# A change to a kernel

A Trainium2 kernel in raw Bass for eight cores. Each change is traced through the code before it is run; then its result is given, and at the end why.

## The inputs

From the reference program:

~~~python
D_MODEL = 1024
BATCH = 8
SEQ = 2048
DEPTH = 1
DEC_BATCH = 128
DEC_SEQ = 8
PAST_LEN = 16384
MIX_WIDTH = D_MODEL
A_WIDTH = MIX_WIDTH // 2
B_WIDTH = MIX_WIDTH - A_WIDTH
H_A = 4
DK_A = A_WIDTH // H_A
DV_A = A_WIDTH // H_A
H_B = 4
DK_B = B_WIDTH // H_B
DV_B = B_WIDTH // H_B
IN_WIDTH = 4 * A_WIDTH + 4 * B_WIDTH
D_FF = 2816
CONV_W = 3
CHUNK = 64
ROPE_BASE = 10000.0
EPS = 1e-6
F32 = jnp.float32
def setup_inputs(seed: int = 0) -> dict:
    key = jax.random.key(seed)
    ks = jax.random.split(key, 20)
    nrm = jax.random.normal
    return {
        "x_prompt": nrm(ks[0], (BATCH, SEQ, D_MODEL), F32),
        "x_sample": nrm(ks[1], (DEC_BATCH, DEC_SEQ, D_MODEL), F32),
        "state_hgrn": 0.3 * nrm(ks[2], (DEPTH, DEC_BATCH, H_A, DK_A, DV_A), F32),
        "state_ret": 0.3 * nrm(ks[3], (DEPTH, DEC_BATCH, H_B, DK_B, DV_B), F32),
        "state_conv": nrm(ks[4], (DEPTH, DEC_BATCH, CONV_W - 1, 2 * D_FF), F32),
        "w_norm1": 1.0 + 0.02 * nrm(ks[5], (DEPTH, D_MODEL), F32),
        "w_in": nrm(ks[6], (DEPTH, D_MODEL, IN_WIDTH), F32) * D_MODEL ** -0.5,
        "hgrn_lb": 0.1 * nrm(ks[7], (DEPTH + 1, A_WIDTH), F32),
        "hgrn_norm_w": 1.0 + 0.02 * nrm(ks[8], (DEPTH, DV_A), F32),
        "ret_norm_w": 1.0 + 0.02 * nrm(ks[9], (DEPTH, DV_B), F32),
        "w_out": nrm(ks[10], (DEPTH, MIX_WIDTH, D_MODEL), F32) * MIX_WIDTH ** -0.5,
        "w_norm2": 1.0 + 0.02 * nrm(ks[11], (DEPTH, D_MODEL), F32),
        "w_ffn_in": nrm(ks[12], (DEPTH, D_MODEL, 2 * D_FF), F32) * D_MODEL ** -0.5,
        "conv_w": nrm(ks[13], (DEPTH, CONV_W, 2 * D_FF), F32) * CONV_W ** -0.5,
        "conv_b": 0.02 * nrm(ks[14], (DEPTH, 2 * D_FF), F32),
        "w_ffn_out": nrm(ks[15], (DEPTH, D_FF, D_MODEL), F32) * D_FF ** -0.5,
        "w_norm_f": 1.0 + 0.02 * nrm(ks[16], (D_MODEL,), F32),
    }
~~~

## The kernel

This version passes the check below. Parts that the changes do not touch are left out, as marked.

~~~python
import contextlib
import numpy as np
import ml_dtypes
import concourse.bass as bass
import concourse.mybir as mybir
from concourse.bass_utils import run_bass_kernel_spmd
F32 = mybir.dt.float32
BF16 = mybir.dt.bfloat16
AF = mybir.ActivationFunctionType
ALU = mybir.AluOpType
AX = mybir.AxisListType
EPS = 1e-6
NT = 17
# ... lines 14 to 28 left out
class Own:
    def __init__(self, sem):
        self.sem, self.n = sem, 0
    def mark(self, ins):
        ins.then_inc(self.sem, 1)
        self.n += 1
        return self.n
def build_program():
# ... lines 37 to 41 left out
    x_d = din("x", [NT * 128, 1024])
# ... lines 43 to 52 left out
    wnf_d = din("wnf", [128, 1024])
    rope_d = din("rope", [NT, 128, 192])
    cbf_d = din("cbf", [128, 388], BF16)
    idf_d = din("idf", [128, 128])
    y_d = dout("y", [NT * 128, 1024])
# ... lines 58 to 62 left out
    x1_d = nc.dram_tensor("x1s", [NT, 128, 1024], F32).ap()
# ... lines 64 to 66 left out
    X = [mem.alloc("X", [128, 1024], F32) for _ in range(4)]
# ... lines 68 to 72 left out
    st = mem.alloc("st", [128, 16], F32)
# ... lines 74 to 81 left out
    S = nc.alloc_sbuf_tensor_at("S", [128, 8, 128], F32, offset=s_off)
    wnf = nc.alloc_sbuf_tensor_at("wnf", [128, 1024], F32, offset=s_off)
# ... lines 84 to 109 left out
    actT = mem.alloc("actT", [128, 22, 512], BF16)
# ... lines 111 to 141 left out
    Wfo = mem.alloc("Wfo", [128, 22, 1024], BF16)
    mem.off = max(r2_end, mem.off)
    xj = mem.alloc("xj", [128, 1024], BF16)
# ... lines 145 to 170 left out
    PS = nc.alloc_psum_tensor("ps", [128, 4096], F32)
    PSb16 = PS[:].bitcast(BF16)
    def bank(i):
        return PS[:, i * 512:(i + 1) * 512]
# ... lines 175 to 242 left out
    def dbank(ti, hf):
        return S0 + (2 * ti + hf) % 3
    XS2 = (2, 3, 0)
    with contextlib.ExitStack() as stack:
        def sem(name):
            return stack.enter_context(nc.semaphore(name))
# ... lines 249 to 252 left out
        l_wout, l_wnf = sem("l_wout"), sem("l_wnf")
        l_wfi = [sem("l_wfi%d" % i) for i in range(10)]
        l_wfo = [sem("l_wfo%d" % i) for i in range(6)]
        l_sin, o_sin = [sem("l_sin%d" % i) for i in range(2)], [sem("o_sin%d" % i) for i in range(2)]
        l_sc, o_sc = [sem("l_sc%d" % i) for i in range(2)], [sem("o_sc%d" % i) for i in range(2)]
        o_x1 = [sem("o_x1_%d" % i) for i in range(4)]
        o_h2, l_h2, o_s, o_nc = sem("o_h2"), sem("l_h2"), sem("o_s"), sem("o_nc")
        l_r = [sem("l_r%d" % i) for i in range(3)]
        o_y = [sem("o_y%d" % i) for i in range(3)]
        own_a, own_d, own_p = sem("own_a"), sem("own_d"), sem("own_p")
        p_init, d_cst, a_cst = sem("p_init"), sem("d_cst"), sem("a_cst")
        a_sq, p_rs, a_xn, t_xn, d_hT = sem("a_sq"), sem("p_rs"), sem("a_xn"), sem("t_xn"), sem("d_hT")
        t_f, t_q, t_rk, t_va, t_vb, t_ga, t_gb = (sem("t_f"), sem("t_q"), sem("t_rk"), sem("t_va"), sem("t_vb"),
                                                  sem("t_ga"), sem("t_gb"))
        a_th, a_ff, a_kk, d_qT, d_kT, d_rope, p_rp = (sem("a_th"), sem("a_ff"), sem("a_kk"), sem("d_qT"), sem("d_kT"),
                                                      sem("d_rope"), sem("p_rp"))
        t_kT, t_qk, a_ktok, a_qk = sem("t_kT"), sem("t_qk"), sem("a_ktok"), sem("a_qk")
        a_va, a_vb, a_ga, a_gb = sem("a_va"), sem("a_vb"), sem("a_ga"), sem("a_gb")
        t_rq, t_q32, d_q32 = sem("t_rq"), sem("t_q32"), sem("d_q32")
        t_sc, d_scm = sem("t_sc"), sem("d_scm")
        t_o, t_u, d_S, p_S, p_Sb = sem("t_o"), sem("t_u"), sem("d_S"), sem("p_S"), sem("p_Sb")
        d_sm = sem("d_sm")
        a_osq, d_mv, p_mv, p_nm, a_on, d_og = (sem("a_osq"), sem("d_mv"), sem("p_mv"), sem("p_nm"), sem("a_on"),
                                               sem("d_og"))
        t_og, a_ogT, t_y, d_x1 = sem("t_og"), sem("a_ogT"), sem("t_y"), sem("d_x1")
        a_sq2, p_rs2, a_xn2, t_xn2, d_h2 = sem("a_sq2"), sem("p_rs2"), sem("a_xn2"), sem("t_xn2"), sem("d_h2")
        p_sinb, d_qz, d_vb, t_so, a_so, t_us, d_us, p_sn, a_sn = (
            sem("p_sinb"), sem("d_qz"), sem("d_vb"), sem("t_so"), sem("a_so"), sem("t_us"), sem("d_us"), sem("p_sn"),
            sem("a_sn"))
        t_up, a_cv, a_cy, d_cv, p_cv, a_sgl, p_act = (sem("t_up"), sem("a_cv"), sem("a_cy"), sem("d_cv"), sem("p_cv"),
                                                      sem("a_sgl"), sem("p_act"))
# ... lines 284 to 289 stand in the diff
            def load_x(i):
                e.dma_start(out=X[i % 4][:], in_=x_d[tile_of(i % 17) * 128:tile_of(i % 17) * 128 + 128, :]
                            ).then_inc(l_x[i % 4], 16)
            def load_rope(i):
                e.dma_start(out=rope[i % 3][:].rearrange("p a c -> p (a c)"), in_=rope_d[tile_of(i)]
                            ).then_inc(l_rope[i % 3], 16)
            def load_sin(u):
                if u >= 2:
                    e.wait_ge(o_sin[u % 2], 16 * (u // 2))
                c = 1024 * (u % 2)
                e.dma_start(out=Sin[u % 2][:].rearrange("p j v -> p (j v)"), in_=ss_d[u // 2, :, c:c + 1024]
                            ).then_inc(l_sin[u % 2], 16)
            def store_sin(u):
                c = 1024 * (u % 2)
                e.wait_ge(p_sn, u + 1)
                e.dma_start(out=nss_d[u // 2, :, c:c + 1024], in_=Sin[u % 2][:].rearrange("p j v -> p (j v)")
                            ).then_inc(o_sin[u % 2], 16)
            n_x1 = [0] * 4
            def store_x1(k):
                e.wait_ge(d_x1, k + 1)
                e.dma_start(out=x1_d[k], in_=X[xslot(k)][:]).then_inc(o_x1[xslot(k)], 16)
                n_x1[xslot(k)] += 1
            def store_h2(k):
                if 4 <= k < 16:
                    e.wait_ge(d_h2, k + 1)
                    e.dma_start(out=h2_d[k], in_=h2st[:].rearrange("p k t -> p (k t)")).then_inc(o_h2, 16)
            load_x(0)
            e.dma_start(out=small[:], in_=small_d).then_inc(l_small, 16)
            e.dma_start(out=cbf[:], in_=cbf_d).then_inc(l_cbf, 16)
            load_x(1)
            load_x(2)
# ... lines 321 to 363 left out
            e.dma_start(out=wnf[:], in_=wnf_d).then_inc(l_wnf, 16)
# ... lines 365 to 371 left out
                e.dma_start(out=ncs_d[:, q * 128:(q + 1) * 128], in_=scR[q % 2][:].rearrange("p f r -> p (f r)")
                            ).then_inc(o_sc[q % 2], 16)
            e.wait_ge(a_xn2, 17)
            e.wait_ge(o_x1[1], 16 * 5)
            e.dma_start(out=cws[:].rearrange("p a f -> p (a f)"), in_=cws_d.rearrange("p a f -> p (a f)")).then_inc(l_cws, 16)
            load_sc(0)
            load_sc(1)
            def load_r(r):
                if r < 3:
                    k = 13 + r
                    e.wait_ge(a_xn2, k + 1)
                    e.wait_ge(o_x1[XS2[r]], 16 * n_x1[XS2[r]])
                else:
                    e.wait_ge(o_y[r % 3], 16 * (r // 3))
                n = DORD[r]
                e.wait_ge(o_x1[xslot(n)], 16 * n_x1[xslot(n)])
                e.dma_start(out=X[XS2[r % 3]][:], in_=x1_d[n]).then_inc(l_r[r % 3], 16)
            for r in range(3):
                load_r(r)
            r = 0
            for s in range(4):
                for q in ((), range(3), range(3, 7), range(7, 11))[s]:
                    store_sc(q)
                    if q + 2 < 11:
                        load_sc(q + 2)
                if s < 3:
                    e.wait_ge(t_up, 44 * (s + 1))
                    e.wait_ge(o_h2, 16 * 12)
                    e.dma_start(out=h2T[:].rearrange("p n k t -> p n (k t)"),
                                in_=h2_d[4 * s + 4:4 * s + 8].rearrange("n p f -> p n f")).then_inc(l_h2, 16)
                if s == 3:
# ... lines 403 to 408 stand in the diff
                        load_r(r + 3)
                    r += 1
            for i in range(2):
# ... lines 412 to 418 stand in the diff
            def load_win(m):
                e.dma_start(out=Win[:, m].rearrange("p k n -> p (k n)"), in_=w_in_d[m], max_dma_last_dim=8192
                            ).then_inc(l_win[m], 16)
            def load_wfi(m):
                e.dma_start(out=Wfi[:, 2 * m:2 * m + 2].rearrange("p c k a f -> p c (k a f)"),
                            in_=w_fi_d[:, 2 * m + 2:2 * m + 4], max_dma_last_dim=8192).then_inc(l_wfi[m + 1], 16)
            def load_wfo(j, ca, cb):
                e.dma_start(out=Wfo[:, ca:cb], in_=w_fo_d[:, ca:cb], max_dma_last_dim=8192).then_inc(l_wfo[j], 16)
            def rs0(i):
                e.wait_ge(a_sq, i + 1)
                k = own.mark(e.tensor_scalar(out=cst[:, 16 + i:17 + i], in0=cst[:, 13 + i:14 + i], scalar1=1.0 / 1024, scalar2=EPS,
                                             op0=ALU.mult, op1=ALU.add))
                e.wait_ge(own_p, k)
                e.tensor_tensor(out=cst[:, 19 + i:20 + i], in0=cst[:, 16 + i:17 + i], in1=mhalf, op=ALU.pow).then_inc(p_rs, 1)
            load_win(FA)
            load_win(QA)
            e.memset(zeros[:], 0.0)
            k = own.mark(e.memset(cst[:, 12:13], -0.5))
            e.wait_ge(own_p, k)
            load_win(RQ)
            load_win(RK)
            rs0(0)
            load_win(VA)
            rs0(1)
            load_win(VB)
            rs0(2)
            load_win(GA)
            load_win(GB)
            e.memset(S[:].rearrange("p h v -> p (h v)"), 0.0)
            for h in range(4):
                e.memset(E[0][:, 4 + h:5 + h], float(GAM[h] ** 128))
# ... lines 450 to 453 left out
            def rsx(i):
                e.wait_ge(a_sq, i + 1)
                k = own.mark(e.tensor_scalar(out=st[:, 1:2], in0=st[:, 0:1], scalar1=1.0 / 1024, scalar2=EPS, op0=ALU.mult,
                                             op1=ALU.add))
                e.wait_ge(own_p, k)
                e.tensor_tensor(out=st[:, 2:3], in0=st[:, 1:2], in1=mhalf, op=ALU.pow).then_inc(p_rs, 1)
            def rs2(k_):
                e.wait_ge(a_sq2, k_ + 1)
                k = own.mark(e.tensor_scalar(out=st[:, 5:6], in0=st[:, 4:5], scalar1=1.0 / 1024, scalar2=EPS, op0=ALU.mult,
                                             op1=ALU.add))
                e.wait_ge(own_p, k)
                e.tensor_tensor(out=st[:, 6:7], in0=st[:, 5:6], in1=mhalf, op=ALU.pow).then_inc(p_rs2, 1)
            def rp(i):
# ... lines 467 to 471 left out
                e.tensor_tensor(out=qtok[:], in0=rt[0][:, 0:4], in1=rt[1][:, 0:4], op=ALU.add)
                e.tensor_tensor(out=ktok[par(i)][:, 4:8], in0=rt[0][:, 4:8], in1=rt[1][:, 4:8], op=ALU.add).then_inc(p_rp, 1)
            def mvp(k):
# ... lines 475 to 478 left out
                j = own.mark(e.tensor_scalar(out=m[:, 4:8], in0=m[:, 0:4], scalar1=-1.0 / 128, scalar2=None, op0=ALU.mult))
                e.wait_ge(own_p, j)
                j = own.mark(e.tensor_tensor(out=m[:, 44:48], in0=m[:, 4:8], in1=m[:, 4:8], op=ALU.mult))
                e.wait_ge(own_p, j)
# ... lines 483 to 486 left out
                j = own.mark(e.tensor_scalar(out=m[:, 24:32], in0=m[:, 8:16], scalar1=1.0 / 128, scalar2=None, op0=ALU.mult))
                e.wait_ge(own_p, j)
                j = own.mark(e.tensor_tensor(out=m[:, 24:32], in0=m[:, 24:32], in1=m[:, 16:24], op=ALU.add))
                e.wait_ge(own_p, j)
                e.tensor_tensor(out=m[:, 32:40], in0=m[:, 24:32], in1=mhalf.broadcast_to([128, 8]), op=ALU.pow).then_inc(p_mv, 1)
                e.wait_ge(p_mv, k + 1)
                e.tensor_tensor(out=m[:, 40:44], in0=m[:, 4:8], in1=m[:, 36:40], op=ALU.mult).then_inc(p_nm, 1)
            def Ssc(k):
                e.wait_ge(d_S, k + 1)
                e.tensor_tensor(out=S[:], in0=S[:], in1=over(E[k % 2][:], 8), op=ALU.mult).then_inc(p_S, 1)
# ... lines 497 to 500 left out
            def esc(u):
                h, j = u // 2, 8 * (u % 2)
                if h < 4:
                    e.wait_ge(d_us, u + 1)
                    e.tensor_tensor(out=Sin[u % 2][:], in0=Sin[u % 2][:], in1=over(ES[:, h, j:j + 8], 8), op=ALU.mult
                                    ).then_inc(p_sn, 1)
                else:
                    e.wait_ge(d_us, u + 1)
                    e.tensor_scalar(out=Sin[u % 2][:], in0=Sin[u % 2][:], scalar1=float(GAM[h - 4] ** 8), scalar2=None, op0=ALU.mult
# ... lines 510 to 549 left out
                        load_wfi(m)
            def tail(c):
                if c == 2:
                    Ssc(15)
                    rs2(14)
                    mvp(15)
                elif c == 3:
                    e.wait_ge(t_o, 16)
                    e.wait_ge(t_u, 16)
                    load_wfo(0, 0, 6)
                    load_wfo(2, 9, 13)
                elif c == 6:
                    mvp(16)
                elif c == 9:
                    e.wait_ge(d_og, 17)
                    e.wait_ge(a_on, 17)
                    load_wfo(1, 6, 9)
                    load_wfo(4, 15, 19)
                elif c == 10:
                    rs2(15)
                elif c == 12:
                    e.wait_ge(t_y, 34)
                    e.dma_start(out=Wfi[:, 16:20].rearrange("p c k a f -> p c (k a f)"), in_=w_fi_d[:, 18:22],
                                max_dma_last_dim=8192).then_inc(l_wfi[9], 16)
                    load_wfo(3, 13, 15)
                elif c == 13:
                    rs2(16)
                elif c == 17:
                    e.wait_ge(t_xn2, 17)
                    e.wait_ge(o_h2, 16 * 12)
# ... lines 580 to 585 stand in the diff
                if r >= 2:
                    e.wait_ge(d_y, r - 1)
                e.tensor_tensor(out=st[:, 10 + r % 2:11 + r % 2], in0=st[:, 9:10], in1=mhalf, op=ALU.pow).then_inc(p_yrs, 1)
            r = 0
            e.wait_ge(l_convw, 16)
            e.wait_ge(t_us, 32)
            def carried(s):
                w0, w1 = convw[:, 0:44], convw[:, 44:88]
                cold = carry[:, s % 2]
                e.wait_ge(a_cy, 44 * s)
                e.tensor_tensor(out=hl[:], in0=cold, in1=w0.rearrange("p (f o) -> p f o", o=1).broadcast_to([128, 44, 2]), op=ALU.mult)
                k = own.mark(e.tensor_tensor(out=hl1[:], in0=cold[:, :, 1], in1=w1, op=ALU.mult))
                e.wait_ge(own_p, k)
                return own.mark(e.tensor_tensor(out=hl[:, :, 0], in0=hl[:, :, 0], in1=hl1[:], op=ALU.add))
            def carried_s(g):
                h_, s_ = hS[g % 2], scR[g % 2][:].rearrange("p f (j r) -> p f j r", r=2)
                def w(a, n):
                    return cws[:, a, 4 * g:4 * g + 4].rearrange("p (f o) -> p f o", o=1).broadcast_to([128, 4, n])
                if g == 0:
                    e.wait_ge(l_cws, 16)
                    e.wait_ge(o_x1[1], 16 * 5)
                if g >= 2:
                    e.wait_ge(p_cvs, 4 * g - 4)
                e.wait_ge(l_sc[g % 2], 16 * (g // 2 + 1))
                e.tensor_tensor(out=h_[:].rearrange("p f j r -> p f (j r)"), in0=scR[g % 2][:], in1=w(0, 32), op=ALU.mult)
                k = own.mark(e.tensor_tensor(out=hS1[:], in0=s_[:, :, :, 1], in1=w(1, 16), op=ALU.mult))
                e.wait_ge(own_p, k)
                e.tensor_tensor(out=h_[:, :, :, 0], in0=h_[:, :, :, 0], in1=hS1[:], op=ALU.add).then_inc(p_hs, 1)
                e.wait_ge(p_hs, g + 1)
            for s in range(4):
                if s == 0:
                    tail(-1)
                else:
                    kc = carried(s)
                    e.wait_ge(own_p, kc)
                for c in range(22):
# ... lines 622 to 624 left out
                    for part in (1, 0):
                        f = 44 * s + 2 * c + (1 - part)
                        gft = part * 22 + c
                        cv = cc[f % 4]
                        if s > 0:
                            e.wait_ge(d_cv, f + 1)
                            e.tensor_tensor(out=cv[:, 0:2], in0=cv[:, 0:2], in1=hl[:, gft, :], op=ALU.add).then_inc(p_cv, 1)
# ... lines 632 to 645 left out
                    if c == 0 and s > 0:
                        e.wait_ge(t_dn, 2 * sum(len(DOWN[x]) for x in range(s)))
                    e.tensor_tensor(out=actT[:, c, :], in0=cc[f % 4][:], in1=sgl[j % 2][:], op=ALU.mult).then_inc(p_act, 1)
                    if q >= 0:
                        cv3 = ccS[q % 2][:].rearrange("p (j t) -> p j t", t=8)
                        e.wait_ge(d_cvs, q + 1)
                        e.tensor_tensor(out=cv3[:, :, 0:2], in0=cv3[:, :, 0:2], in1=hS[(q // 4) % 2][:, q % 4], op=ALU.add
# ... lines 653 to 658 left out
        def tensor(e):
# ... lines 660 to 688 left out
            def rowproj(bk, m, i):
                e.wait_ge(l_win[m], 16)
                for k in range(8):
                    ins = e.matmul(bank(bk), lhsT=hT[i % 3][:, k, :], rhs=Win[:, m, k, :], start=k == 0, stop=k == 7)
# ... lines 693 to 770 left out
            def Psc(i):
# ... lines 772 to 780 left out
                if i >= 2 and i + 1 < NT:
# ... lines 782 to 832 left out
            def Py(k, hf):
                if hf == 0:
# ... lines 835 to 840 left out
                for j in range(8):
                    ins = e.matmul(bank(O0 + hf), lhsT=ogT[:, j, :], rhs=Wout[:, j, hf * 512:(hf + 1) * 512],
# ... lines 843 to 862 left out
            def su(u, i):
# ... lines 864 to 873 left out
                for gi in range(2):
                    p0 = 64 * (u % 2) + 32 * gi
                    e.matmul(bank(S0 + gi), lhsT=ktok[1][p0:p0 + 32, h, :], rhs=vblk[p0:p0 + 32].rearrange("p j v -> p (j v)"),
# ... lines 877 to 915 left out
            for i in range(3, 17):
# ... lines 917 to 932 left out
                if i + 1 < NT:
# ... lines 934 to 963 left out
            def Pdn(s, ti, hf, nd, c):
                n = DOWN[s][ti]
                if nd == 0 and c in WFO:
                    e.wait_ge(l_wfo[WFO.index(c)], 16)
                if n == 16:
                    if hf == 0:
                        e.wait_ge(d_acs, c + 1)
                    lhs = actS[:, c, :]
                else:
                    if ti == 0 and hf == 0:
                        e.wait_ge(p_act, 22 * s + c + 1)
                    lhs = actT[:, c, (n % 4) * 128:(n % 4 + 1) * 128]
                return e.matmul(bank(dbank(ti, hf)), lhsT=lhs, rhs=Wfo[:, c, hf * 512:(hf + 1) * 512], start=c == 0, stop=c == 21)
            for s in range(4):
                if s > 0:
                    e.wait_ge(l_h2, 16 * s)
                for c in range(22):
# ... lines 981 to 985 left out
                    for part in (1, 0):
                        f = 44 * s + 2 * c + (1 - part)
# ... lines 988 to 997 left out
                        for k in range(8):
                            w = W01[:, c, k, part, :] if c < 2 else Wfi[:, c - 2, k, part, :]
                            ins = e.matmul(bank(f % 4), lhsT=w, rhs=h2T[:, :, k, :], start=k == 0, stop=k == 7)
                        ins.then_inc(t_up, 1)
                        if s == 0 and part == 1:
# ... lines 1003 to 1007 left out
                    if q >= 0:
                        cS, pS = q // 2, 1 - q % 2
                        bk = (O1, O0)[q % 2]
# ... lines 1011 to 1015 left out
                        if q % 2 == 1:
                            e.wait_ge(d_dn, 2 * sum(len(DOWN[x]) for x in range(s)))
                        for k in range(8):
                            w = W01[:, cS, k, pS, :] if cS < 2 else Wfi[:, cS - 2, k, pS, :]
                            ins = e.matmul(quarter(bk, 0), lhsT=w, rhs=h2S[:, k, :], start=k == 0, stop=k == 7)
                        ins.then_inc(t_us2, 1)
                    if s == 0:
                        tail(c)
                if s == 0:
                    e.wait_ge(d_x1, 17)
                    e.wait_ge(d_h2, 17)
                    for c0_, c1_ in ((0, 13), (13, 22)):
                        for nd in range(3):
                            for c in range(c0_, c1_):
                                ins = Pdn(s, nd // 2, nd % 2, nd, c)
                            if c1_ == 22:
                                ins.then_inc(t_dn, 1)
                    nd = 3
                else:
                    e.wait_ge(d_dn, nd)
                    for hf in range(2):
                        for c in range(21):
                            Pdn(s, 0, hf, nd + hf, c)
                    for hf in range(2):
                        Pdn(s, 0, hf, nd + hf, 21).then_inc(t_dn, 1)
                    nd += 2
                for ti, n in enumerate(DOWN[s]):
                    for hf in range(2):
                        if 2 * ti + hf < (3 if s == 0 else 2):
                            continue
                        if s > 0 and (ti, hf) == (1, 0):
# ... lines 1047 to 1052 stand in the diff
                        nd += 1
        def scalar(e):
            own = Own(own_a)
            def sqx(i):
                e.wait_ge(l_x[i % 4], 16 * (i // 4 + 1))
                if i >= 3:
                    e.wait_ge(t_xn, i)
                e.activation(out=xn[first(i)][:], in_=X[i % 4][:], func=AF.Square,
                             accum_out=cst[:, 13 + i:14 + i] if i < 3 else st[:, 0:1]).then_inc(a_sq, 1)
            def xnx(i):
                e.wait_ge(p_rs, i + 1)
                e.activation(out=xn[first(i)][:], in_=X[i % 4][:], func=AF.Identity,
                             scale=cst[:, 19 + i:20 + i] if i < 3 else st[:, 2:3]).then_inc(a_xn, 1)
            def thx(i):
                e.wait_ge(t_f, i + 1)
                if i >= 3:
                    e.wait_ge(d_kT, i)
                e.activation(out=th[first(i)][:].rearrange("p h t -> p (h t)"), in_=bank(fbank(i)), func=AF.Tanh, scale=0.5).then_inc(a_th, 1)
            def ffx(i):
                e.wait_ge(a_th, i + 1)
                for h in range(4):
                    e.activation(out=(ff[first(i)][:, h, 0:128] if i > 0 else ff8[:, h, :]), in_=th[first(i)][:, h, :], func=AF.Identity, scale=c1[:, h:h + 1], bias=c0[:, h:h + 1]
                                 ).then_inc(a_ff, 1)
            def kkx(i):
                e.wait_ge(a_ff, 4 * i + 4)
                for h in range(4):
                    ins = e.activation(out=th[first(i)][:, h, :], in_=th[first(i)][:, h, :], func=AF.Identity, scale=nc1[:, h:h + 1],
                                       bias=c1[:, h:h + 1])
                ins.then_inc(a_kk, 1)
            def vax(i):
                e.wait_ge(t_va, i + 1)
                if i >= 2:
                    e.wait_ge(t_u, i - 1)
                e.activation(out=vv[par(i)][:, 0:4, :].rearrange("p h d -> p (h d)"), in_=bank(vabank(i)), func=AF.Copy).then_inc(a_va, 1)
# ... lines 1087 to 1095 left out
            def gax(i):
# ... lines 1097 to 1099 left out
                e.activation(out=sg[gset(i)][:, 0:4, :].rearrange("p h d -> p (h d)"), in_=bank(gabank(i)), func=AF.Silu).then_inc(a_ga, 1)
            def gbx(i):
# ... lines 1102 to 1104 left out
                e.activation(out=sg[gset(i)][:, 4:8, :].rearrange("p h d -> p (h d)"), in_=bank(gbbank(i)), func=AF.Silu).then_inc(a_gb, 1)
# ... lines 1106 to 1122 left out
            def osq(k):
# ... lines 1124 to 1133 left out
                e.activation(out=sq[:], in_=src, func=AF.Square).then_inc(a_osq, 1)
# ... lines 1135 to 1158 left out
            def sq2(k):
# ... lines 1160 to 1162 left out
                e.activation(out=xn2[:], in_=X[xslot(k)][:], func=AF.Square, accum_out=st[:, 4:5]).then_inc(a_sq2, 1)
            def xn2x(k):
                e.wait_ge(p_rs2, k + 1)
                e.activation(out=xn2[:], in_=X[xslot(k)][:], func=AF.Identity, scale=st[:, 6:7]).then_inc(a_xn2, 1)
# ... lines 1167 to 1195 left out
            for i in range(2, 17):
# ... lines 1197 to 1205 left out
                if i + 1 < NT:
# ... lines 1207 to 1259 left out
            for s in range(4):
# ... lines 1261 to 1264 left out
                for c in range(22):
                    for part in (1, 0):
                        f = 44 * s + 2 * c + (1 - part)
                        gft = part * 22 + c
                        cv, up = cc[f % 4], bank(f % 4)
# ... lines 1270 to 1278 left out
                        if s >= 2 and c == 0 and part == 1:
                            e.wait_ge(p_cv, 44 * (s - 1))
                        e.activation(out=carry[:, (s + 1) % 2, gft, :], in_=up[:, 510:512], func=AF.Copy).then_inc(a_cy, 1)
                        if f % 2 == 1:
                            silu(f - 1)
                        elif f == 2:
                            ogTx(14)
                        elif f == 14:
                            ogTx(15)
                    q = sample_ft(s, c)
                    if q >= 0:
                        cS, pS = q // 2, 1 - q % 2
                        gft = pS * 22 + cS
                        up = quarter((O1, O0)[q % 2], 0)
                        e.wait_ge(t_us2, q + 1)
                        if q == 0:
                            e.wait_ge(o_x1[1], 16 * 5)
                        if q >= 2:
                            e.wait_ge(p_cvs, q - 1)
                            if q % 2:
                                e.wait_ge(d_acs, q // 2)
                            else:
                                e.wait_ge(a_sgs, q // 2)
                        e.wait_ge(p_hs, q // 4 + 1)
                        e.activation(out=scR[(q // 4) % 2][:, q % 4, :].rearrange("p (j r) -> p j r", r=2),
                                     in_=up.rearrange("p (j t) -> p j t", t=8)[:, :, 6:8], func=AF.Copy).then_inc(a_nc, 1)
                        e.activation(out=ccS[q % 2][:], in_=up, func=AF.Identity, scale=convw[:, 88 + gft:89 + gft],
                                     bias=convw[:, 132 + gft:133 + gft]).then_inc(a_cvs, 1)
                    j = sample_pair(s, c)
                    if j >= 0:
                        silus(2 * j)
# ... lines 1310 to 1315 stand in the diff
                    e.activation(out=xj[:], in_=X[XS2[r % 3]][:], func=AF.Square, accum_out=st[:, 8:9]).then_inc(a_ysq, 1)
                    r += 1
        def vector(e):
            own = Own(own_d)
            def hTx(i):
                e.wait_ge(t_xn, i + 1)
                if i >= 3:
                    e.wait_ge(t_gb, i - 2)
                e.tensor_tensor(out=hT[i % 3][:], in0=heads(bankb(t1bank(i)), 8), in1=wn1b, op=ALU.mult).then_inc(d_hT, 1)
            marks = {}
            def scan(i):
                p_ = Pc[first(i)]
                if i >= 3:
                    e.wait_ge(d_kT, i)
                    e.wait_ge(d_qT, i)
                    e.wait_ge(own_d, marks["E"])
                if i == 0:
                    e.wait_ge(a_ff, 4)
                    f3, p3 = ff8.rearrange("p h (j t) -> p (h j) t", t=8), p_[:].rearrange("p h (j t) -> p (h j) t", t=8)
                    for a, b, d in ((f3, p3, 1), (p3, f3, 2), (f3, p3, 4)):
                        e.tensor_tensor(out=b[:, :, d:8], in0=a[:, :, d:8], in1=a[:, :, 0:8 - d], op=ALU.mult)
                        k = own.mark(e.tensor_copy(out=b[:, :, 0:d], in_=a[:, :, 0:d]))
                        e.wait_ge(own_d, k)
                    marks["P"] = k
                    marks["E"] = own.mark(e.tensor_copy(out=ES[:], in_=p_[:].rearrange("p h (j t) -> p h j t", t=8)[:, :, :, 7]))
                    return
                for h in range(4):
                    e.wait_ge(a_ff, 4 * i + h + 1)
                    ins = e.tensor_tensor_scan(out=p_[:, h, :], data0=ff[first(i)][:, h, 0:128], data1=zeros[:], initial=1.0,
                                               op0=ALU.mult, op1=ALU.add)
                marks["P"] = own.mark(ins)
# ... lines 1347 to 1349 left out
                marks["E"] = own.mark(e.tensor_copy(out=E[(i - 1) % 2][:, 0:4], in_=p_[:, :, 127]))
            def recip(i):
                e.wait_ge(own_d, marks["P"])
                if i == 0:
                    marks["R"] = own.mark(e.reciprocal(out=ff8, in_=Pc[0][:]))
                    return
                f_ = ff[first(i)]
                k = own.mark(e.reciprocal(out=f_[:, :, 128:129], in_=Pc[first(i)][:, :, 127:128]))
                e.wait_ge(own_d, k)
                for h in range(4):
                    ins = e.tensor_tensor_scan(out=f_[:, h, 127:0:-1], data0=f_[:, h, 127:0:-1], data1=zeros[:, 0:127],
                                               initial=f_[:, h, 128:129], op0=ALU.mult, op1=ALU.add)
                marks["R"] = own.mark(ins)
            def qTx(i):
                src = heads(bank(qbank(i)))
# ... lines 1365 to 1370 left out
                e.tensor_tensor(out=dst, in0=src, in1=Pc[first(i)][:], op=ALU.mult).then_inc(d_qT, 1)
            def kTx(i):
# ... lines 1373 to 1378 left out
                if i == 1:
                    e.tensor_tensor(out=qk32[:, 1, 0:4], in0=th_[:], in1=ff_, op=ALU.mult)
                dst = (kTS[:, 0:4], kT1[:])[i] if i < 2 else qkT[:, 1, 0:4]
                e.tensor_tensor(out=dst, in0=th_[:], in1=ff_, op=ALU.mult).then_inc(d_kT, 1)
            def ropex(i):
# ... lines 1384 to 1387 left out
                def rot(t0, t1, g0, ng):
# ... lines 1389 to 1391 left out
                    e.tensor_tensor(out=t0.rearrange("p g (f d) -> p (g f) d", f=2),
                                    in0=src4[:, g0:g0 + ng].rearrange("p g f d -> p (g f) d"), in1=cs, op=ALU.mult)
                    e.tensor_tensor(out=t1[:, :, 0:64], in0=src4[:, g0:g0 + ng, 1, :], in1=ns, op=ALU.mult)
                    return e.tensor_tensor(out=t1[:, :, 64:128], in0=src4[:, g0:g0 + ng, 0, :], in1=sn, op=ALU.mult)
                if i == 1:
                    for a in range(2):
                        k = own.mark(rot(rtf[0][:], rtf[1][:], 4 * a, 4))
                        e.wait_ge(own_d, k)
                        k = own.mark(e.tensor_tensor(out=qk32tok[:, a], in0=rtf[0][:], in1=rtf[1][:], op=ALU.add))
# ... lines 1401 to 1404 left out
            def q32():
                e.wait_ge(t_q32, 1)
                e.tensor_copy(out=qk32[:, 0, 4:8], in_=heads(bank(S0)))
                e.tensor_copy(out=qk32[:, 1, 4:8], in_=heads(bank(S1))).then_inc(d_q32, 1)
            def mask(i):
# ... lines 1410 to 1412 left out
                e.tensor_tensor(out=scmS[:] if i == 0 else scm[:], in0=heads(PS[:, S0 * 512:(S1 + 1) * 512], 8),
                                in1=rows(maskS if i == 0 else maskP, 8), op=ALU.mult).then_inc(d_scm, 1)
            def Sadd(k):
# ... lines 1416 to 1418 left out
                e.tensor_tensor(out=S[:], in0=heads(PS[:, S0 * 512:(S1 + 1) * 512], 8), in1=S[:], op=ALU.add).then_inc(d_S, 1)
            def stats(k):
                m = mv[k % 2]
                o2 = heads(bank(O1)) if k < 16 else oS[:, 4:8]
# ... lines 1423 to 1425 left out
                e.tensor_reduce(out=m[:, 0:4], in_=o2, axis=AX.X, op=ALU.add).then_inc(d_sm, 1)
                e.tensor_reduce(out=m[:, 8:16], in_=sq[:], axis=AX.X, op=ALU.add).then_inc(d_mv, 1)
            def ogx(k):
                e.wait_ge(a_on, k + 1)
                e.wait_ge(a_gb, pos(k) + 1)
                e.tensor_tensor(out=og[:], in0=og[:], in1=sg[gset(pos(k))][:], op=ALU.mult).then_inc(d_og, 1)
            def x1x(k):
                if k == 16:
                    e.wait_ge(l_x[1], 16 * 5)
                for hf in range(2):
                    Xh = X[xslot(k)][:, hf * 512:(hf + 1) * 512]
                    e.wait_ge(t_y, 2 * k + hf + 1)
                    ins = e.tensor_tensor(out=Xh, in0=bank(O0 + hf), in1=Xh, op=ALU.add)
                ins.then_inc(d_x1, 1)
            def h2x(k):
# ... lines 1441 to 1449 left out
                e.tensor_tensor(out=dst, in0=heads(bankb(S1), 8), in1=wn2b, op=ALU.mult).then_inc(d_h2, 1)
# ... lines 1451 to 1461 left out
            def vb(u):
                h = u // 2
                if u % 2 == 0:
                    if u >= 2:
                        e.wait_ge(t_us, 2 * u)
                    e.tensor_tensor(out=vblk[:], in0=vv[1][:, h:h + 1, :].broadcast_to([128, 4, 128]), in1=over(vmask, 4),
                                    op=ALU.mult).then_inc(d_vb, 1)
            def uadd(u):
                e.wait_ge(p_sinb, u + 1)
                for gi in range(2):
                    Sf = Sin[u % 2][:, 4 * gi:4 * gi + 4].rearrange("p j v -> p (j v)")
                    e.wait_ge(t_us, 2 * u + gi + 1)
                    ins = e.tensor_tensor(out=Sf, in0=bank(S0 + gi), in1=Sf, op=ALU.add)
# ... lines 1475 to 1478 left out
            e.tensor_scalar(out=c0, in0=cst[:, 28:32], scalar1=0.25, scalar2=0.75, op0=ALU.mult, op1=ALU.add).then_inc(d_cst, 1)
            e.tensor_scalar(out=c1, in0=cst[:, 28:32], scalar1=-0.25, scalar2=0.25, op0=ALU.mult, op1=ALU.add).then_inc(d_cst, 1)
            e.tensor_scalar(out=nc1, in0=cst[:, 28:32], scalar1=0.25, scalar2=-0.25, op0=ALU.mult, op1=ALU.add).then_inc(d_cst, 1)
# ... lines 1482 to 1503 left out
            for i in range(2, 17):
# ... lines 1505 to 1523 left out
                if i + 1 < NT:
# ... lines 1525 to 1529 left out
            def tail(c):
                if c == -1:
                    ogx(14)
                elif c == 0:
                    mask(16)
                elif c == 1:
                    x1x(14)
                    Sadd(15)
                elif c == 2:
                    stats(15)
                elif c == 5:
                    ogx(15)
                elif c == 6:
                    stats(16)
                    h2x(14)
                elif c == 8:
                    ogx(16)
                elif c == 9:
                    x1x(15)
                elif c == 12:
                    h2x(15)
                    x1x(16)
                elif c == 16:
                    h2x(16)
            def products(q):
                e.wait_ge(a_sgs, q // 2 + 1)
                e.wait_ge(p_cvs, q + 1)
                e.tensor_tensor(out=actS[:, q // 2, :], in0=ccS[q % 2][:], in1=sglS[:], op=ALU.mult).then_inc(d_acs, 1)
            def yx(r):
                xs = X[XS2[r % 3]]
# ... lines 1560 to 1565 stand in the diff
            for s in range(4):
                if s == 0:
                    tail(-1)
                for c in range(22):
                    for part in (1, 0):
                        f = 44 * s + 2 * c + (1 - part)
                        gft = part * 22 + c
                        w0, w1 = convw[:, gft:gft + 1], convw[:, 44 + gft:45 + gft]
                        cv, up = cc[f % 4], bank(f % 4)
                        e.wait_ge(a_cv, f + 1)
                        e.wait_ge(a_cy, f + 1)
                        k = own.mark(e.scalar_tensor_tensor(out=cv[:, 1:512], in0=up[:, 0:511], scalar=w1, in1=cv[:, 1:512],
                                                            op0=ALU.mult, op1=ALU.add))
                        e.wait_ge(own_d, k)
                        e.scalar_tensor_tensor(out=cv[:, 2:512], in0=up[:, 0:510], scalar=w0, in1=cv[:, 2:512],
                                               op0=ALU.mult, op1=ALU.add).then_inc(d_cv, 1)
                    q = sample_ft(s, c)
                    if q >= 0:
                        cS, pS = q // 2, 1 - q % 2
                        gft = pS * 22 + cS
                        w0, w1 = convw[:, gft:gft + 1], convw[:, 44 + gft:45 + gft]
                        up3 = quarter((O1, O0)[q % 2], 0).rearrange("p (j t) -> p j t", t=8)
                        cv3 = ccS[q % 2][:].rearrange("p (j t) -> p j t", t=8)
                        e.wait_ge(a_cvs, q + 1)
                        k = own.mark(e.scalar_tensor_tensor(out=cv3[:, :, 1:8], in0=up3[:, :, 0:7], scalar=w1, in1=cv3[:, :, 1:8],
                                                            op0=ALU.mult, op1=ALU.add))
                        e.wait_ge(own_d, k)
                        e.scalar_tensor_tensor(out=cv3[:, :, 2:8], in0=up3[:, :, 0:6], scalar=w0, in1=cv3[:, :, 2:8], op0=ALU.mult,
                                               op1=ALU.add).then_inc(d_cvs, 1)
                    j = sample_pair(s, c)
                    if j >= 0:
                        products(2 * j + 1)
                    if s == 0:
                        tail(c)
                    if c == 1 and s > 0:
                        yx(r)
                        r += 1
                for ti, n in enumerate(DOWN[s]):
                    xs = XS2[nd // 2 % 3]
                    e.wait_ge(l_r[nd // 2 % 3], 16 * (nd // 6 + 1))
# ... lines 1606 to 1611 stand in the diff
                        yx(r)
                        r += 1
            yx(r)
        block.sync(sync)
        block.gpsimd(pool)
        block.tensor(tensor)
        block.scalar(scalar)
        block.vector(vector)
    return nc
def _consts():
    bf = ml_dtypes.bfloat16
    s = np.arange(128)
    ident = np.eye(128, dtype=np.float32)
    maskP = (s[:, None] <= s[None, :]).astype(np.float32)
    maskS = ((s[:, None] <= s[None, :]) & ((s[:, None] // 8) == (s[None, :] // 8))).astype(np.float32)
    vmask = ((s[:, None] // 8) % 4 == np.arange(4)[None, :]).astype(np.float32)
    cbf = np.concatenate([ident, maskP, maskS, vmask], axis=1).astype(bf)
    half = 64
    inv = (1.0 / (np.float32(10000.0) ** (np.arange(half, dtype=np.float32) / np.float32(half)))).astype(np.float32)
    rope = np.zeros((NT, 128, 3, 64), dtype=np.float32)
    for gi in range(NT):
        p = (gi * 128 + s) if gi < 16 else (PAST_LEN + (s % 8))
        ang = (p.astype(np.float32)[:, None] * inv[None, :]).astype(np.float32).astype(np.float64)
        rope[gi, :, 0], rope[gi, :, 1], rope[gi, :, 2] = np.cos(ang), np.sin(ang), -np.sin(ang)
    tab = np.zeros((128, 32), dtype=np.float32)
    for a, tau in ((0, s), (1, s % 8)):
        for h in range(4):
            tab[:, 4 * a + h] = GAM[h] ** (-(tau + 1.0)) * (128.0 ** -0.5)
            tab[:, 8 + 8 * a + h] = EPS
            tab[:, 12 + 8 * a + h] = EPS * GAM[h] ** (-2.0 * (tau + 1.0))
    return cbf, rope.reshape(NT, 128, 192), tab, ident
FT_ORDER = [p * 22 + c for c in range(22) for p in (1, 0)]
_CACHE = {}
def kernel(x_prompt, x_sample, state_hgrn, state_ret, state_conv, w_norm1, w_in, hgrn_lb,
# ... lines 1646 to 1663 left out
    wnf = np.ascontiguousarray(np.broadcast_to(np.asarray(w_norm_f, f32)[None, :], (128, 1024)))
# ... lines 1665 to 1669 left out
    shared = {
        "w_in": win, "w_out": wout, "w_fi": wfi, "w_fo": wfo,
        "cws": np.ascontiguousarray(convw[:, 0:88].reshape(128, 2, 44)[:, :, FT_ORDER]), "small": small, "tab": tab, "convw": convw, "wnf": wnf, "rope": rope, "cbf": cbf, "idf": ident,
    }
    in_maps = []
    for c in range(8):
        xs = np.concatenate([np.asarray(x_prompt[c], f32), np.asarray(x_sample[16 * c:16 * c + 16], f32).reshape(128, 1024)], axis=0)
        m = dict(shared)
        m["x"] = np.ascontiguousarray(xs)
# ... lines 1679 to 1697 left out
~~~

## The check

Each version is built for the chip and then run in the instruction-level simulator with its race detector on. The run must end, and the outputs must be finite and agree with the reference within bounds. A version can fail by a data race, a semaphore race, a deadlock, NaN or inf, wrong values, a read of memory that it has not written, or a refusal by the build. The simulator fills memory that was never written with NaN and refuses most reads of bytes that still belong to an earlier tile.

## Change 1, to the kernel above

~~~diff
--- before.py
+++ after.py
@@ -284,6 +284,7 @@
         t_us2, p_hs, a_nc, a_cvs, d_cvs, p_cvs, a_sgs, d_acs = (sem("t_us2"), sem("p_hs"), sem("a_nc"), sem("a_cvs"),
                                                                 sem("d_cvs"), sem("p_cvs"), sem("a_sgs"), sem("d_acs"))
         l_cws = sem("l_cws")
+        d_yl = sem("d_yl")
         t_dn, d_dn, a_ysq, p_yrs, d_y = sem("t_dn"), sem("d_dn"), sem("a_ysq"), sem("p_yrs"), sem("d_y")
         block = stack.enter_context(nc.Block())
         def sync(e):
@@ -403,6 +404,12 @@
                     e.wait_ge(a_cy, 176)
                     e.dma_start(out=ncp_d, in_=carry[:, 0].rearrange("p f r -> p (f r)")).then_inc(o_nc, 16)
                 for n in DOWN[s]:
+                    if r == NT - 1:
+                        for hf, ready in enumerate((d_yl, d_y)):
+                            e.wait_ge(ready, 1 if hf == 0 else NT)
+                            e.dma_start(out=y_d[n * 128:(n + 1) * 128, hf * 512:hf * 512 + 512],
+                                        in_=X[XS2[r % 3]][:, hf * 512:hf * 512 + 512]).then_inc(o_y[r % 3], 16)
+                        break
                     e.wait_ge(d_y, r + 1)
                     e.dma_start(out=y_d[n * 128:(n + 1) * 128, :], in_=X[XS2[r % 3]][:]).then_inc(o_y[r % 3], 16)
                     if r + 3 < NT:
@@ -412,7 +419,7 @@
                 e.wait_ge(o_sin[i], 16 * 8)
                 e.wait_ge(o_sc[i], 16 * (6 - i))
             for i in range(3):
-                e.wait_ge(o_y[i], 16 * ((NT - i + 2) // 3))
+                e.wait_ge(o_y[i], 16 * ((NT - i + 2) // 3 + (i == (NT - 1) % 3)))
             e.wait_ge(o_nc, 16)
         def pool(e):
             own = Own(own_p)
@@ -580,6 +587,13 @@
                     load_wfo(5, 19, 22)
             def yrs(r):
                 e.wait_ge(a_ysq, r + 1)
+                if r == NT - 1:
+                    e.wait_ge(a_ysq, r + 2)
+                    k = own.mark(e.tensor_tensor(out=st[:, 12:13], in0=st[:, 12:13], in1=st[:, 13:14], op=ALU.add))
+                    e.wait_ge(own_p, k)
+                    e.wait_ge(a_ysq, r + 3)
+                    k = own.mark(e.tensor_tensor(out=st[:, 8:9], in0=st[:, 12:13], in1=st[:, 14:15], op=ALU.add))
+                    e.wait_ge(own_p, k)
                 k = own.mark(e.tensor_scalar(out=st[:, 9:10], in0=st[:, 8:9], scalar1=1.0 / 1024, scalar2=EPS, op0=ALU.mult,
                                              op1=ALU.add))
                 e.wait_ge(own_p, k)
@@ -1047,6 +1061,15 @@
                             e.wait_ge(d_cvs, sample_thru(s))
                         else:
                             e.wait_ge(d_dn, nd - 2)
+                        if nd == 2 * NT - 1:
+                            for part in range(2):
+                                e.wait_ge(d_dn, nd - 2 + part)
+                                bk = dbank(ti, hf + part)
+                                for c in range(22):
+                                    ins = e.matmul(bank(bk)[:, 0:256], lhsT=actT[:, c, (n % 4) * 128:(n % 4 + 1) * 128],
+                                                   rhs=Wfo[:, c, 512 + 256 * part:768 + 256 * part], start=c == 0, stop=c == 21)
+                                ins.then_inc(t_dn, 1)
+                            break
                         for c in range(22):
                             ins = Pdn(s, ti, hf, nd, c)
                         ins.then_inc(t_dn, 1)
@@ -1310,6 +1333,13 @@
                     if s == 0:
                         tail(c)
                 for n in DOWN[s]:
+                    if r == NT - 1:
+                        e.wait_ge(p_yrs, r)
+                        for j, (b0, b1) in enumerate(((0, 512), (512, 768), (768, 1024))):
+                            e.wait_ge(d_dn, 2 * r + 1 + j)
+                            e.activation(out=xj[:, b0:b1], in_=X[XS2[r % 3]][:, b0:b1], func=AF.Square, accum_out=st[:, 12 + j:13 + j]
+                                         ).then_inc(a_ysq, 1)
+                        break
                     e.wait_ge(d_dn, 2 * r + 2)
                     if r >= 1:
                         e.wait_ge(p_yrs, r)
@@ -1560,6 +1590,12 @@
                 if r == 0:
                     e.wait_ge(l_wnf, 16)
                 e.wait_ge(p_yrs, r + 1)
+                if r == NT - 1:
+                    e.scalar_tensor_tensor(out=xs[:, 0:512], in0=xs[:, 0:512], scalar=st[:, 10 + r % 2:11 + r % 2], in1=wnf[:, 0:512],
+                                           op0=ALU.mult, op1=ALU.mult).then_inc(d_yl, 1)
+                    e.scalar_tensor_tensor(out=xs[:, 512:1024], in0=xs[:, 512:1024], scalar=st[:, 10 + r % 2:11 + r % 2],
+                                           in1=wnf[:, 512:1024], op0=ALU.mult, op1=ALU.mult).then_inc(d_y, 1)
+                    return
                 e.scalar_tensor_tensor(out=xs[:], in0=xs[:], scalar=st[:, 10 + r % 2:11 + r % 2], in1=wnf[:], op0=ALU.mult, op1=ALU.mult
                                        ).then_inc(d_y, 1)
             nd = r = 0
@@ -1606,6 +1642,12 @@
                     for hf in range(2):
                         Xh = X[xs][:, hf * 512:(hf + 1) * 512]
                         e.wait_ge(t_dn, nd + 1)
+                        if nd == 2 * NT - 1:
+                            for part in range(2):
+                                Xq = X[xs][:, 512 + 256 * part:768 + 256 * part]
+                                e.wait_ge(t_dn, nd + 1 + part)
+                                e.tensor_tensor(out=Xq, in0=bank(dbank(ti, hf + part))[:, 0:256], in1=Xq, op=ALU.add).then_inc(d_dn, 1)
+                            break
                         e.tensor_tensor(out=Xh, in0=bank(dbank(ti, hf)), in1=Xh, op=ALU.add).then_inc(d_dn, 1)
                         nd += 1
                     if ti > 0:
~~~

### Trace

1. The hunks, in order.
 - New semaphore `d_yl`.
 - Sync: for `r == NT - 1`, two half-row stores from `X[XS2[r % 3]]`, gated by `d_yl` and `d_y`, both incrementing `o_y[r % 3]`.
 - Sync end: the final `o_y` count grows by one for one slot.
 - Pool `yrs`: for the last r, sums `st` columns 12, 13 and 14 into column 8 and waits on `a_ysq` r+1, r+2 and r+3.
 - Tensor: at `nd == 2 * NT - 1` one 512-column half becomes two 256-column parts in two PSUM banks, with two `t_dn` increments.
 - Scalar: last square split in three, accumulating to `st` 12 to 14.
 - Vector `yx`: last scale split in two.
 - Vector drain: last half split in two, with two `d_dn` increments.

2. Indices. NT is 17, so there are 34 halves, nd 0 to 33. The last tile is r=16, with nd=32 (hf 0) and nd=33 (hf 1). `2 * NT - 1` is 33, so the special branch is met only at hf=1 of the last tile. Each `break` leaves a loop that has no further trip, and the skipped `nd += 1` has no later reader: the vector `xs` was chosen at nd=32, `XS2[16 % 3] = XS2[1] = 3`, the slot that Sync and Scalar use.

3. PSUM banks. `dbank` is `S0 + (2 * ti + hf) % 3`. Let p be the position 2ti+1 of nd=33. Part 0 uses p%3, last used by nd=30. Part 1 calls `dbank(ti, 2)`, which is (p+1)%3, last used by position p-2, nd=31. Is each drained before it is overwritten? `e.wait_ge(d_dn, nd - 2 + part)` gives 31 for part 0, so nd=30 is drained, and 32 for part 1, so nd=31 is drained. The bank of nd=32, (p-1)%3, is the third one, so vector may drain it while either part runs. The two parts never share a bank, so the vector drain of part 0 does not meet the matmuls of part 1. The Trainium skill's PSUM page makes a same-bank meeting of two engines an error; the bank choice avoids it.

4. Accumulation flags. Each part runs c 0 to 21 with `start=c == 0, stop=c == 21` in its own bank; the first matmul clears that bank's bits, and the old contents there have been drained. Columns: `rhs` is 512:768, then 768:1024; the outputs are [128, 256] fp32, half a bank. Shapes agree.

5. Operand readiness. The branch bypasses `Pdn`, dropping its waits. `l_wfo` is waited only for `nd == 0`, long before on the same engine. `p_act` is waited only at `ti == 0 and hf == 0`. With the last tile in `actT`, that earlier wait of this s has already been executed. `Pdn` also has an `n == 16` case reading `actS`, which the new lines omit. Would the last n be 16? `DOWN` stands in a part left out, so it is not decided here. The printed `Pdn` only shows that tile 16 is not first in its group, since otherwise no `p_act` wait would be emitted there.

6. Vector drain. At nd=33: wait `t_dn` 34, then per part 34 and 35. PE increments at the last matmul of each part, giving 34 and 35; the Trainium skill says matmuls complete in program order. `Xq` columns 512:768 and 768:1024 match the weight columns. `d_dn` ends at 35; no printed wait asks for more. The old scalar wait of 2r+2=34 is replaced for this tile.

7. Scalar squares. At r=16: `p_yrs` 16, then `d_dn` 33, 34 and 35 for columns 0:512, 512:768 and 768:1024. `d_dn` 33 means nd=32 landed; 34 is part 0; 35 is part 1. Each read follows its own drain. `xj` slices are disjoint among the three, and the preceding full write is covered by `p_yrs` 16, which follows `a_ysq` 16. `st` is [128, 16], so columns 12 to 14 are in bounds. The printed uses of `st` are columns 0 to 2, 4 to 6 and 8 to 11; the new ones overlap none. The existing `st[:, 8:9]` accumulation is reused each r without a clear, so `accum_out` replaces rather than adds, and the three new columns need no zeroing.

8. Pool sum. `a_ysq` is 16 before the last tile and 17, 18, 19 after the three squares. `yrs(16)` waits 17, then 18, and adds column 13 to 12; `own_p` closes the in-place result; wait 19; column 14 is added into 8; `own_p` again before `tensor_scalar` reads 8. Column 8's earlier reader was closed by the own mark in `yrs(15)`, and its scalar writer by `a_ysq` 16. The mean still divides the full 1024-column sum by 1024. The operands are fp32 in SBUF, legal for this engine.

9. Cycle question: can Scalar's early `p_yrs` 16 wait block vector? `yrs(15)` needs `a_ysq` 16 and `d_y` 14. Vector's calls lag by one tile: `yx(14)` precedes the last tile's drains and `yx(15)` follows them. Those drains need only `t_dn`, and PE needs only `d_dn` up to 32. `yrs(16)` needs `d_y` 15, supplied by `yx(14)`. The chain ends at `yx(16)` on `p_yrs` 17. No cycle.

10. Last scale. `yx(16)` comes from the final `yx(r)`. `p_yrs` 17 follows `a_ysq` 19, which follows `d_dn` 35, so both the scalar reads and vector's own earlier writes of `xs` are complete. `st` column 10 was last read by `yx(14)`; Pool's `wait_ge(d_y, r - 1)`, 15, protects it. The two instructions write disjoint halves; `d_yl` becomes 1, `d_y` becomes 17.

11. Stores. Half 0 waits `d_yl` 1, half 1 waits `d_y` 17, and the columns match. While half 0 is read, vector writes only 512:1024. Both DMAs share `o_y[1]`: is a partial count observable? The DMA page warns against two in-flight transfers meeting an intermediate wait. The last reload of this slot, `load_r(16)`, waited 16*5, before these stores were issued. The remaining wait is final: stores at r = 1, 4, 7, 10, 13, 16 are 6, plus one is 7, and (17-1+2)//3 + 1 = 7. The wait demands the full 112, so it can pass only when both have landed.

12. Weighing. No printed line gives a race, a missed count or a cycle. The riskiest new access is part 1's matmul into the bank of nd=31; `e.wait_ge(d_dn, nd - 2 + part)` closes it at 32. The remaining doubt is the unseen order in `DOWN`: a last tile of 16 would give wrong values, but no printed line says so. The forecast is a pass.

Verdict before the run: it passes the check (chance of passing: 86 in 100).

### Result

The version passed the check. It also gave the right result on a Trainium2 chip.

## Why change 1 passed

A near version failed with a data race:

~~~text
PsumBankConflict: PSUM bank conflict (core 0): PE WRITE(ps) and the earlier DVE READ(ps) both use PSUM bank 5, partitions 0-31, and nothing orders them: the earlier instruction is DVE instruction #984 and engine PE is only synchronized with DVE instructions through #983.
Prior Instruction I-14262 : DVE TensorTensor out=[dt.float32@X_3_45_set+512:[[1024, 128], [1, 512]]] in=[dt.float32@ps_set+2560:[[4096, 128], [1, 512]], dt.float32@X_3_45_set+512:[[1024, 128], [1, 512]]] op=AluOpType.add  update:S[d_dn]++1
[cut]
~~~

From that version to this one:

~~~diff
--- before.py
+++ after.py
@@ -1064,4 +1064,5 @@
                         if nd == 2 * NT - 1:
                             for part in range(2):
+                                e.wait_ge(d_dn, nd - 2 + part)
                                 bk = dbank(ti, hf + part)
                                 for c in range(22):
~~~

The tightest place is part 1 of the split last half. At `nd == 2 * NT - 1`, nd is 33. Part 1 writes `dbank(ti, hf + part)`, one place on in the rotation `S0 + (2 * ti + hf) % 3`. That is the bank nd=31 used, not the bank of nd=30 that an unsplit half would reuse.

The existing `e.wait_ge(d_dn, nd - 2)` asks for 31, which covers the drains of nd 0 to 30. That suffices for part 0 only. The added `e.wait_ge(d_dn, nd - 2 + part)` asks for 32 before part 1, so the drain of nd=31 is complete too.

The near version lacks only this line. Its message names PE writing bank 5 against a DVE add that reads `ps_set+2560` (2560 / 512 = bank 5) into a 512-wide second half of an X row. It adds that PE is synchronized only through #983, while the reader is #984. The pair is likely the drains of nd=30 and nd=31, consecutive on DVE, with the count stopping one short.

The deciding rule is in the message and in the Trainium skill's PSUM page: two engines must not touch one bank and quadrant unordered. Part 0, part 1 and nd=32 take three different banks, so the split adds no further meeting there.

The trace in hindsight. The forecast was right. Step 3 decided it: it gave nd=30 to part 0, nd=31 to part 1, and the counts 31 and 32, and step 12 named the same access as riskiest. The near version's failure confirms that choice. Recounted: `d_dn` ends at 35, `a_ysq` at 19, and `o_y[1]` at 7 × 16 = 112. One sentence of step 9 is false: the drains do not need only `t_dn`, since vector also waits `e.wait_ge(l_r[nd // 2 % 3], 16 * (nd // 6 + 1))`, which is 96 on `l_r[1]` for the last tile. That count comes from `load_r(16)`, which Sync issues after the store of r=13 and so after `d_y` 14 from `yx(13)`, earlier on vector, so the step's conclusion of no cycle stands.

Step 5 rested on a left-out line, the order in `DOWN`. The pass makes a last tile of 16 unlikely, since the new matmuls read `actT` rather than `actS` and would give wrong values.

To carry over. When the last matmul group is split across a rotating set of PSUM banks, recompute for each part which earlier drain last read its bank, and check that the wait's count rises with the part.
